# A change to a kernel

A Trainium2 kernel in raw Bass. Each change is traced through the code before it is run; then its result is given, and at the end why.

## The inputs

From the reference program:

~~~python
D_MODEL = 1024
BATCH = 1
SEQ = 512
DEPTH = 1
CHUNK = 64
POOL_WIDTH = D_MODEL // 2
POOL_GROUPS = 4
POOL_GROUP_DIM = POOL_WIDTH // POOL_GROUPS
POOL_WINDOWS = (2, 4, 8, 16)
CONV_WIDTH = D_MODEL // 2
CONV_K = 31
D_FF = 4 * D_MODEL
IN_COLS = POOL_WIDTH + 2 * CONV_WIDTH + 2 * D_MODEL
EPS = 1e-6
NSA_HEADS = 8
NSA_KV_GROUPS = 2
NSA_HPG = NSA_HEADS // NSA_KV_GROUPS
NSA_HEAD_DIM = 64
N_NSA_BRANCH = 3
CMP_LEN = 32
CMP_STRIDE = 16
CMP_HIDDEN = 128
SLC_LEN = 64
SLC_TOPK = 16
WINDOW = 512
Q_BLOCK = 128
FORCE_SCORE = 1.0e4
GLA_HEADS = 4
GLA_DK = 64
GLA_DV = 128
GLA_GATE_RANK = 16
GLA_GATE_TAU = 16.0
GLA_CHUNK = 64
ROPE_THETA = 500000.0
ROPE_DIM = NSA_HEAD_DIM // 4
D_FF_2 = (8 * D_MODEL + 3 * 256 - 1) // (3 * 256) * 256
NEG_INF = -1e30
NSA_Q_COLS = NSA_HEADS * NSA_HEAD_DIM
NSA_KV_COLS = N_NSA_BRANCH * 2 * NSA_KV_GROUPS * NSA_HEAD_DIM
NSA_GATE_COLS = NSA_HEADS * N_NSA_BRANCH
GLA_QK_COLS = GLA_HEADS * GLA_DK
GLA_V_COLS = GLA_HEADS * GLA_DV
def setup_inputs(seed=0):
    out = dict(first_inputs(seed))
    for name, value in second_inputs(seed + 1).items():
        if name != "x":
            out[name + "_2"] = value
    return out
def setup_inputs(seed=0):
    import zlib
    import numpy as np
    out = dict(_drawn_inputs(seed))
    spreads = {}
    factors = {'conv_b': 2.851,
     'conv_ln_b': 5.95,
     'norm_mix_2': 6.48,
     'cmp_pe_k_2': 8.0,
     'cmp_pe_v_2': 38.038,
     'cmp_k_w1_2': 3.97,
     'cmp_k_w2_2': 4.038,
     'gla_gate_b_2': 5.708,
     'gla_norm_2': 8.0,
     'norm_ffn_2': 17.057}
    for name, (base, spread) in spreads.items():
        noise = np.random.default_rng([zlib.crc32(name.encode()), seed]).standard_normal(out[name].shape)
        drawn = base * np.exp(spread * noise) if base else spread * noise
        out[name] = jnp.asarray(drawn.astype(out[name].dtype))
    for name, factor in factors.items():
        out[name] = (out[name] * factor).astype(out[name].dtype)
    return out
~~~

## The kernel

This version passes the check below. Parts that the changes do not touch are left out, as marked.

~~~python
import itertools
import numpy as np
import concourse.bass as bass
from concourse import mybir
from contextlib import ExitStack
P = 128
T = 512
D = 1024
KT = D // P
TT = T // P
POOL_G = 4
CONV_K = 31
# ... lines 13 to 18 left out
GLA_H, GLA_DK, GLA_DV = 4, 64, 128
# ... lines 20 to 40 left out
    def wait(self, eng, back=0):
# ... lines 42 to 77 left out
def build(nc, a, out):
    f32, f32r, bf16 = mybir.dt.float32, mybir.dt.float32r, mybir.dt.bfloat16
    ALU, ACT, AX = mybir.AluOpType, mybir.ActivationFunctionType, mybir.AxisListType
    ADD, SUB, MUL, MAX = ALU.add, ALU.subtract, ALU.mult, ALU.max
    def at(name, shape, dt, kb):
        return nc.alloc_sbuf_tensor_at(name, [P] + shape, dt, offset=16512 + int(kb * KB))
    def f(ap):
        return ap.bitcast(f32)
# ... lines 86 to 142 left out
    def S(name):
        if name not in sems:
            sems[name] = ctx.enter_context(nc.semaphore(name))
        return sems[name]
# ... lines 147 to 163 left out
    N_SLABS = s_at
# ... lines 165 to 206 left out
    A = at("gla_attn", [GLA_H, T], f32, R1 + 16)
# ... lines 208 to 210 left out
    VG = at("v_gla", [TT, GLA_H, GLA_DV], f32, R1 + 40)
# ... lines 212 to 214 left out
    QL, KL = at("q_level", [2, T], f32, R1 + 55), at("k_level", [2, T], f32, R1 + 59)
    QLS, KLS = [at("q_level_even", [2, T], f32, R1), QL], [at("k_level_even", [2, T], f32, R1 + 4), KL]
# ... lines 217 to 221 left out
    ST = at("gla_state", [2, 3, GLA_DV], f32, R1 + 63)
# ... lines 223 to 245 left out
    AHI, ALO = at("ffn_in_hi", [8, 4, T // 2], f32r, R1), at("ffn_in_lo", [8, 4, T // 2], f32r, R1 + 32)
    ASUM = at("ffn_in_sums", [4, 4, T // 2], f32, R1 + 48)
# ... lines 248 to 270 left out
    SCORE = [M[0:2], G[2:4]]
# ... lines 272 to 278 left out
    SIDE = [slice(0, HALF), slice(HALF, T)]
    FFN_ROOT, FFN_RSTD = 5, 3
    SF, N_W = PH["fgate0"][0], 11
    W_SLAB = [PH[f"fgate{w}"][0] - SF for w in range(N_W)]
    W_OF = {W_SLAB[w]: w for w in range(1, N_W)}
    SPLIT_AT = [SF + sum(3 if x in W_OF else 1 for x in range(f_)) for f_ in range(N_SLABS - SF + 1)]
# ... lines 285 to 287 left out
    ORDER = (1, 6, 7, 5, 2, 3, 4)
    JOINS = 8
    U2_AT, U3_AT, U4_AT, C22_AT, C11_AT, C12_AT, C21_AT, SCALED_AT = range(1, 9)
    def done_at(w, p):
        return 7 * (w - 1) + ORDER.index(p) + 1
# ... lines 293 to 300 left out
        before = 16 * sum(PIECES[x] for x in RING_SLABS if x < SF and SLOT[x] == f_ % 3 - 1) if f_ % 3 else 32
# ... lines 302 to 306 left out
    def _(sp):
        for t in range(TT):
            sp.dma_start(XTOK[:, t, :], a["x"][0, t * P:(t + 1) * P, :]).then_inc(S(f"x_loaded{t}"), 16)
        def load(s, pieces):
# ... lines 311 to 319 left out
            if s in PREV:
                sp.wait_ge(S("lo_done"), PREV[s] + 1)
# ... lines 322 to 391 left out
        def ffn_load(f_, pieces):
            if f_ == 0:
                sp.wait_ge(S("block_full"), BLOCKS_BEFORE[PH["wout"][0]])
            elif f_ == 1:
                sp.wait_ge(S("lo_done"), PH["wout"][0] + 4)
# ... lines 397 to 402 left out
        def gate_up_load(w):
            for n, src in enumerate((w_g, w_u)):
                f_ = W_SLAB[w] + n
# ... lines 406 to 424 left out
    def _(pe):
# ... lines 426 to 436 left out
        def slab(s, hi, lo, kts=range(KT), ready=None):
            pe.wait_ge(S("lo_done"), s + 1)
# ... lines 439 to 444 left out
        def first_slab(s, blocks, hi_base, lo_base):
# ... lines 446 to 449 left out
            for w in (hi_of, lo_of):
                if w is lo_of:
                    pe.wait_ge(S("lo_done"), s + 1)
# ... lines 453 to 471 left out
        def mean_rows(src, start, stop, bank=M[0]):
# ... lines 473 to 508 left out
        pe.wait_ge(S("lo_done"), s + 1)
# ... lines 510 to 524 left out
        def half_depth(name, j, hi, lo, first=0, count=4):
            s0, _, b0, _ = PH[name]
            pe.wait_ge(S("lo_done"), s0 + j + 1)
# ... lines 528 to 572 left out
        def half_spread(half, bank):
            rows = slice(64 * half, 64 * half + 64)
# ... lines 575 to 578 left out
        pe.wait_ge(S("lo_done"), PH["wo"][0] + 4)
# ... lines 580 to 591 left out
        def first_up():
            s, m = PH["up0"][0], PH["up0"][2]
            pe.wait_ge(S("lo_done"), s + 2)
# ... lines 595 to 637 left out
        pe.wait_ge(S("lo_done"), PH["down3"][0] + 4)
# ... lines 639 to 660 left out
        def first_in():
            blocks = [(s0, 0, m0), (s0 + 1, 0, m0 + 1), (s0 + 1, P, m0 + 2)]
            pe.wait_ge(S("lo_done"), s0 + 2)
# ... lines 664 to 696 left out
        pe.wait_ge(S("lo_done"), s0 + 3)
# ... lines 698 to 704 left out
        for j in range(2):
            rows = slice(32 * j, 32 * j + 32)
# ... lines 707 to 723 left out
        def level(l):
# ... lines 725 to 730 left out
            for j in range(2):
                banks = take(2 * j), take(2 * j + 1)
                last = TT // 2 - 1 if l < LEVELS else TT - 1
                for c in range(last + 1):
                    cs = slice(c * P, (c + 1) * P)
                    for q in range(2):
                        rows = slice(GLA_DK * q, GLA_DK * q + GLA_DK)
                        keys = KG_TURNED[rows, j, c // 2, :] if l == LEVELS and c % 2 else kl[rows, j, cs]
                        mm = nc.tensor.matmul(banks[q][:, cs], keys, ql[rows, j, cs], start=True, stop=True)
                        if c == last:
                            mm.then_inc(S("level_full"), 1)
        def half(j, b, inside=None, at_kt=0):
            s = s0 + j
            m = BLOCKS_BEFORE[s] + b
            if b == 0:
                pe.wait_ge(S("lo_done"), s + 1)
            gemm(s, m, range(KT), P * b, h(HHI), h(HLO), lambda n: inside() if inside and n == at_kt else None)
        def v_branch(i):
            pe.wait_ge(*evac_at(BLOCKS_BEFORE[s0 + 7] + 3 + 2 * i))
            to_tokens(VS[i], take(0), "vb_T")
        def gate_block(x):
            half(12 + x // 2, x % 2)
        for k in range(8):
            if k in (4, 6):
                half(7 + k // 2, 0, lambda: v_branch(k // 2 - 2), 4)
            elif k < LEVELS:
                half(7 + k // 2, k % 2)
            if k < LEVELS:
                level(k)
        half(10, 1, lambda: level(LEVELS), 2)
        pe.wait_ge(S("kl_ready"), 2 * LEVELS + 2)
        for j in range(2):
            to_tokens(KL[:, j, :], take(j), "k_T")
        half(11, 0)
        misc[0].wait(pe)
        misc[1].wait(pe)
        for j in range(2):
            bank = take(2 + j)
            for c in range(3):
                for q in range(2):
                    hd = 2 * j + q
                    mm = nc.tensor.matmul(bank[q * 64:q * 64 + 64, c * P:(c + 1) * P], KTOK[:, c, hd * 64:hd * 64 + 64],
                                          VG[:, c, hd, :], start=True, stop=True)
            mm.then_inc(S("update_full"), 1)
        half(11, 1)
        misc[2].wait(pe)
        misc[3].wait(pe)
        pe.wait_ge(S("ql_ready"), 2 * LEVELS + 2)
        for j in range(2):
            banks = take(2 * j), take(2 * j + 1)
# ... lines 781 to 793 stand in the diff
            pe.wait_ge(S("gla_sq_ready"), hd + 1)
            bank = take(0) if hd == 0 else bank
            nc.tensor.matmul(bank[32 * hd:32 * hd + 32, :], INV[128][:, 0:32], SQH[hd], start=True, stop=True).then_inc(S("gla_mean"), 1)
        gate_block(2)
        pe.wait_ge(S("gla_rstd"), 1)
        for hd in range(GLA_H):
            nc.tensor.matmul(take((hd + 1) % 4)[:], ONE32[32 * hd:32 * hd + 32, :], RS4[32 * hd:32 * hd + 32, :],
                             start=True, stop=True).then_inc(S("gla_rstd_full"), 1)
        gate_block(3)
        pe.wait_ge(*evac_at(BLOCKS_BEFORE[s0 + 11] + 1))
        gate_block(4)
        pe.wait_ge(S("cmp_loaded"), 16 * 4)
        pe.wait_ge(S("gpsimd_step"), WINDOWS_DONE)
        bank = take(2)
        for j in range(16):
            for kv in range(2):
                mm = nc.tensor.matmul(bank[64 * kv:64 * kv + 64, 0:P], ZP[:, kv, j, :], W1[kv][:, j, :], start=j == 0, stop=j == 15)
        mm.then_inc(S("hidden_full"), 1)
        gate_block(5)
        def gate_part(x, first, last):
            s = s0 + 12 + x // 2
            m, b = BLOCKS_BEFORE[s] + x % 2, x % 2
            if first == 0:
                pe.wait_ge(S("lo_done"), s + 1)
                pe.wait_ge(evac[m % 4], m // 4 + 1)
            for n in range(first, last):
                w, y = ((hi_of, HHI), (hi_of, HLO), (lo_of, HHI))[n % 3]
                mm = nc.tensor.matmul(G[m % 4][:], w(s)[:, n // 3, P * b:P * b + P], y[:, n // 3, :], start=n == 0, stop=n == 23)
            if last == 24:
                mm.then_inc(S("block_full"), 1)
        misc[2].wait(pe)
        nc.tensor.transpose(take(3)[:, 0:P], HX[:], IDENT[:]).then_inc(S("hidden_T"), 1)
        gate_part(6, 0, 8)
        misc[3].wait(pe)
        bank = take(0)
        for g in range(2):
            mm = nc.tensor.matmul(bank[64 * g:64 * g + 64, 0:N_CMP], W2[0][:], HXT[:, g, 0:N_CMP], start=True, stop=True)
        mm.then_inc(S("kc_full"), 1)
        bank = take(1)
# ... lines 833 to 838 left out
        banks = take(2), take(3)
        for g in range(2):
            nc.tensor.matmul(banks[g][:].rearrange("p (t h n) -> p t h n", h=4, n=32), IDENTB[:],
                             CMPMB[:].unsqueeze(2).broadcast_to([P, TT, 4, 32]), start=True, stop=False)
        for t in range(TT):
            for q in range(4):
                o = P * t + 32 * q
                for g in range(2):
                    mm = nc.tensor.matmul(banks[g][:, o:o + N_CMP], QR[64 * g:64 * g + 64, q, t * P:(t + 1) * P],
# ... lines 848 to 860 left out
        def gate_matmuls(first, last):
            for x in range(first, last):
                bl, kt, n = x // 24, x % 24 // 3, x % 3
                m, s = mM + bl, sM + bl // 2
                if x % 48 == 0:
                    pe.wait_ge(S("lo_done"), s + 1)
# ... lines 867 to 878 left out
        def scores(step):
            t, i, q = step // 8, step % 8 // 4, step % 4
            banks, w = SCORE[step % 2], t * P
            if step >= 2:
                pe.wait_ge(S("exp_done"), 2 * step - 2)
            for g in range(2):
                rows = slice(64 * g, 64 * g + 64)
                nc.tensor.matmul(banks[g][:, 0:w + P], QT[rows, q, w:w + P], KR[rows, i, 0:w + P],
# ... lines 887 to 934 left out
        for j in range(4):
            pe.wait_ge(S("lo_done"), s0 + j + 1)
# ... lines 937 to 943 left out
        def right_of(t, tsum, p, pair):
            if p in (5, 6, 4):
                return tsum[:, (5, 6, 4).index(p), pair, :]
            c0 = P * (p in (7, 3))
            return t[:, 2 * pair + (p in (2, 3)), c0:c0 + P]
        def product(w, p):
            f_ = W_SLAB[w]
            pe.wait_ge(S("lo_done"), SPLIT_AT[f_] + PART_OF[p])
            n = done_at(w, p) - 5
            if n >= 0:
                pe.wait_ge(*p_read(n // 7 + 1, ORDER[n % 7]))
            bank, a_ = p_bank(w, p), LEFT_OF[p]
            for pair in range(4):
                hi = right_of(FHI_[f_ % 2], FSUMH[w % 2], p, pair)
                lo = right_of(FLO_[f_ % 3], FSUML[w % 2], p, pair)
                for n, (w_, x) in enumerate(((hi, AHI), (hi, ALO), (lo, AHI))):
                    mm = nc.tensor.matmul(bank[:, 0:HALF], w_, x[:, a_, pair, :], start=pair == 0 and n == 0,
                                          stop=pair == 3 and n == 2)
            mm.then_inc(S("products"), 1)
        def up_block(w, b, between=lambda k: None):
            f_, m = W_SLAB[w] + 1, PH[f"fup{w}"][2] + b
            if b == 0:
                pe.wait_ge(S("lo_done"), SPLIT_AT[f_] + 1)
            pe.wait_ge(evac[m % 4], m // 4 + 1)
            for k in range(KT):
                between(k)
                a_ = 2 * (k % 2)
                for n, (w_, x) in enumerate(((FHI_[f_ % 2], AHI), (FHI_[f_ % 2], ALO), (FLO_[f_ % 3], AHI))):
# ... lines 972 to 974 left out
        def down_block(c, j, b):
            f_ = PH[f"fdown_{c}"][0] - SF + j
            m = PH[f"fdown_{c}"][2] + 4 * j + b
            if b == 0:
                pe.wait_ge(S("lo_done"), SPLIT_AT[f_] + 1)
# ... lines 980 to 984 left out
                for n, (w, x) in enumerate(((FHI_[f_ % 2], ACTH), (FHI_[f_ % 2], ACTL), (FLO_[f_ % 3], ACTH))):
                    mm = nc.tensor.matmul(G[m % 4][:], wide(w)[:, k, P * b:P * b + P], x[:, e, :],
                                          start=k == 0 and n == 0, stop=k == 3 and n == 2)
            mm.then_inc(S("block_full"), 1)
        def last_down(j, b, first, last):
            f_, m = PH["fdown2"][0] - SF + j, PH["fdown2"][2] + 2 * j + b
            if first == 0:
                pe.wait_ge(S("lo_done"), SPLIT_AT[f_] + 1)
                pe.wait_ge(evac[m % 4], m // 4 + 1)
            for n in range(first, last):
                k, (w, x) = n // 3, ((FHI_[f_ % 2], ACTH), (FHI_[f_ % 2], ACTL), (FLO_[f_ % 3], ACTH))[n % 3]
                if j == 0 and n % 3 == 0:
                    pe.wait_ge(S("hlo_ready"), fbase + 16 + k + 1)
                mm = nc.tensor.matmul(G[m % 4][:], w[:, k, P * b:P * b + P], x[:, k, :], start=n == 0, stop=n == 17)
            if last == 18:
                mm.then_inc(S("block_full"), 1)
        def tile(t, k):
            return t[:, 2 * (k % 2):2 * (k % 2) + 2, k // 2, :]
        def first_gate(b, k):
            m = PH["fgate0"][2] + b
            for n, (w_, x) in enumerate(((FHI_[0], AHI), (FHI_[0], ALO), (FLO_[0], AHI))):
                mm = nc.tensor.matmul(G[m % 4][:].rearrange("p (a n) -> p a n", n=HALF), w_[:, k, P * b:P * b + P], tile(x, k),
                                      start=k == 0 and n == 0, stop=k == KT - 1 and n == 2)
            return mm
        pe.wait_ge(S("lo_done"), SPLIT_AT[0] + 1)
        for b in range(2):
            pe.wait_ge(evac[(PH["fgate0"][2] + b) % 4], (PH["fgate0"][2] + b) // 4 + 1)
            for k in range(KT - 1):
                pe.wait_ge(S("ffn_in_lo"), k + 1)
                first_gate(b, k)
        pe.wait_ge(S("ffn_in_lo"), KT)
        for b in range(2):
            first_gate(b, KT - 1).then_inc(S("block_full"), 1)
        pe.wait_ge(S("sq_added"), 3 * KT)
        mean_rows(SQA[:], True, False)
        pe.wait_ge(S("ysq_ready"), 2 * KT)
        mean_rows(SQ[1][:], False, True).then_inc(S("mean_ready"), 1)
        up_block(0, 0, lambda k: spread_rstd(M[1], FFN_ROOT) if k == 3 else None)
        up_block(0, 1)
        for w in range(1, N_W):
            for p in ORDER:
                product(w, p)
            for b in range(2):
                up_block(w, b)
            if w in LAST_W[0:4]:
                for j in range(2):
                    for b in range(4):
                        down_block(LAST_W.index(w), j, b)
        last_down(0, 0, 0, 12)
        last_down(0, 1, 0, 12)
        last_down(0, 0, 12, 18)
        last_down(0, 1, 12, 18)
        for j in (1, 2):
            for b in range(2):
                last_down(j, b, 0, 18)
        E_SLAB = N_SLABS - 1 - SF
        def end_block(q):
            half, b = q // 2, q % 2
            pe.wait_ge(evac[(END + q) % 4], (END + q) // 4 + 1)
            cols = slice(half * HALF, (half + 1) * HALF)
            for k in range(6):
                for n, (w, x) in enumerate(((FHI_[E_SLAB % 2], ACTH), (FHI_[E_SLAB % 2], ACTL), (FLO_[E_SLAB % 3], ACTH))):
                    mm = nc.tensor.matmul(GE[q][:, 0:HALF], w[:, k, P * b:P * b + P], x[:, k, cols],
                                          start=k == 0 and n == 0, stop=k == 5 and n == 2)
            mm.then_inc(S("block_full"), 1)
        def end_mean(half, src, start, stop):
            for t in range(2):
                tok = slice((2 * half + t) * P, (2 * half + t + 1) * P)
                mm = nc.tensor.matmul(MEAN_BANKS[half][:, t:t + 1], src[:, tok], INV[1024][:, 0:1],
                                      start=start and t == 0, stop=stop and t == 1)
            return mm
        def out_cols(t, ks):
            for k in ks:
                mm = nc.tensor.transpose(OUT_BANKS[2 * t + k // 4][:, (k % 4) * P:(k % 4 + 1) * P], XG[:, k, t * P:(t + 1) * P], IDENT[:])
            if k % 4 == 3:
                mm.then_inc(S("out_T"), 1)
        pe.wait_ge(S("lo_done"), SPLIT_AT[E_SLAB] + 1)
        for q in range(3):
            end_block(q)
        pe.wait_ge(S("x_gained"), KT + 6)
        pe.wait_ge(S("end_gained"), 2)
# ... lines 1066 to 1091 left out
    def _(act):
# ... lines 1093 to 1205 left out
        for k in range(KT):
# ... lines 1207 to 1215 left out
            cols = SIDE[0] if k >= 6 else slice(0, T)
# ... lines 1217 to 1251 left out
        nc.scalar.activation(RSTD[:], M[2][:], ACT.Copy).then_inc(S("mlp_rstd"), 1)
# ... lines 1253 to 1280 left out
        for k in range(KT):
# ... lines 1282 to 1291 left out
            cols = SIDE[0] if k >= 6 else slice(0, T)
# ... lines 1293 to 1322 left out
        nc.scalar.activation(RSTD[:], M[2][:], ACT.Copy).then_inc(S("mlp_rstd"), 1)
# ... lines 1324 to 1339 left out
        for j in range(2):
            act.wait_ge(read[2 + j], 1)
            same.inc(A_(SQ[j][:], QL[:, j, :], ACT.Abs))
# ... lines 1343 to 1354 left out
        def v_out(hd):
            act.wait_ge(S("v_T"), hd + 1)
            A_(VG[:, :, hd, :], M[hd][:].rearrange("p (c d) -> p c d", d=P), ACT.Copy).then_inc(read[hd], 1)
# ... lines 1358 to 1421 left out
        act.wait_ge(S("gla_out_full"), 4)
# ... lines 1423 to 1510 left out
        def hi_space(f_):
            if f_ == 0:
                act.wait_ge(S("lo_done"), PH["wout"][0] + 3)
# ... lines 1514 to 1517 left out
        def even_hi(f_):
            hi_space(f_)
            act.wait_ge(S("summed"), 2 * W_OF[f_] - 1)
            A_(upper(FHI_[f_ % 2], 0), upper(FRAW[f_ % 3], 0), ACT.Copy).then_inc(S("hi_done"), 1)
        def sums_hi(f_):
            act.wait_ge(S("summed"), 2 * W_OF[f_])
            A_(FSUMH[W_OF[f_] % 2][:], FSUM[W_OF[f_] % 2][:], ACT.Copy).then_inc(S("hi_done"), 1)
        def odd_hi(f_):
            A_(upper(FHI_[f_ % 2], 1), upper(FRAW[f_ % 3], 1), ACT.Copy).then_inc(S("hi_done"), 1)
        def down_hi(f_):
            if f_ < N_SLABS - SF:
                hi_space(f_)
                act.wait_ge(*ffn_raw_full(f_))
                A_(part(FHI_[f_ % 2], SF + f_), part(FRAW[f_ % 3], SF + f_), ACT.Copy).then_inc(S("hi_done"), 1)
        def gained(tile):
            if tile >= 2:
                act.wait_ge(S("ffn_in_part"), tile // 2)
            A_(XGN[:, tile % 2, :], XT[:, tile, :], ACT.Copy, scale=col("norm_ffn_2", tile)).then_inc(S("x_gained"), 1)
        def input_sums_hi(pair):
            act.wait_ge(S("ffn_in_part"), pair + 1)
            A_(AHI[:, 4:8, pair, :], ASUM[:, :, pair, :], ACT.Copy).then_inc(S("ffn_in_hi"), 1)
        for k in range(KT):
            if k in (0, 2, 4):
                split_hi(s0 + k // 2 + 1)
            if k == 6:
                down_hi(0)
            if k == KT - 1:
                A_(TMP16[:, 0:1], EPSB[:], ACT.Sqrt)
                down_hi(1)
            act.wait_ge(*evac_at(b0 + k))
            A_(AHI[:, 2 * (k % 2):2 * (k % 2) + 2, k // 2, :], XT[:, k, :].rearrange("p (a n) -> p a n", n=HALF), ACT.Copy,
               scale=col("norm_ffn_2", k)).then_inc(S("ffn_in_hi"), 1)
            last(k, b0 + k, 0)
            if k in (2, 4):
                gained(k - 2)
                gained(k - 1)
            if k in (3, 5):
                input_sums_hi((k - 3) // 2)
# ... lines 1556 to 1563 stand in the diff
                act.wait_ge(S("joined"), JOINS * (w - 2) + C11_AT)
            A_(JP1[:], p_bank(w, 1)[:, 0:HALF], ACT.Copy).then_inc(S("copied"), 1)
        def gate_tanh(w, b):
            act.wait_ge(S("joined"), JOINS * (w - 1) + SCALED_AT)
            A_(SQ[b][:], FGATE[:, b, :], ACT.Tanh, scale=0.5).then_inc(S("ffn_tanh"), 1)
        def act_hi(w, b):
            act.wait_ge(*evac_at(PH[f"fup{w}"][2] + b))
            A_(ACTH[:, (2 * w + b) % KT, :], FUP[:, b, :], ACT.Copy, scale=0.5).then_inc(S("fhi_ready"), 1)
# ... lines 1572 to 1583 stand in the diff
            f_ = W_SLAB[w]
            down_hi(f_ + 1)
            copy_p1(w)
            if w - 1 not in LAST_W:
                act_hi(w - 1, 1)
            if f_ + 2 in W_OF:
                even_hi(f_ + 2)
                sums_hi(f_ + 2)
            else:
                down_hi(f_ + 2)
            gate_tanh(w, 0)
            gate_tanh(w, 1)
            if f_ + 2 in W_OF:
                odd_hi(f_ + 2)
            act_hi(w, 0)
            if w in LAST_W[0:4]:
                down_hi(f_ + 3)
                act_hi(w, 1)
                even_hi(f_ + 4)
                sums_hi(f_ + 4)
                odd_hi(f_ + 4)
        act_hi(N_W - 1, 1)
        s0, _, b0, _ = PH["fdown2"]
        last = x_square(3 * KT)
        for k in range(6):
            if k % 2 == 0:
                down_hi(s0 - SF + k // 2 + 1)
            last(k, b0 + k, 0)
            A_(XG[:, k, :], XT[:, k, :], ACT.Copy, scale=col("norm_final_2", k)).then_inc(S("x_gained"), 1)
        A_(TMP16[:, 0:1], EPSB[:], ACT.Sqrt)
        def end_square(q):
            act.wait_ge(*evac_at(END + q))
            cols = slice(q // 2 * HALF, (q // 2 + 1) * HALF)
            A_(SQE[:, q % 2, cols], XT[:, 6 + q % 2, cols], ACT.Square).then_inc(S("end_squared"), 1)
        def end_root(half):
            act.wait_ge(S("mean_ready"), 7 + half)
# ... lines 1620 to 1634 left out
    def _(dve):
        V = nc.vector
# ... lines 1637 to 1644 left out
        def split_lo(s):
            if s < N_SLABS:
                dve.wait_ge(S("hi_done"), s + 1)
                V.tensor_tensor(part(lo_of(s), s), part(raw_of(s), s), f(part(hi_of(s), s)), SUB).then_inc(S("lo_done"), SLABS_AT[s])
# ... lines 1649 to 1697 left out
        dve.wait_ge(S("lo_done"), 1)
        for k in range(KT):
            dve.wait_ge(S("hhi_ready"), k + 1)
            V.tensor_tensor(HLO[:, k, :], HN[:, k, :], f(HHI[:, k, :]), SUB).then_inc(S("hlo_ready"), 1)
# ... lines 1702 to 1739 left out
        def pooled(g):
            dve.wait_ge(S("window_summed"), g + 1)
            total, u, w = S2[g % 2], UP[g % 2], 2 << g
            V.scalar_tensor_tensor(PLD[:, g, 16:T], total[:, 32:16 + T], 1.0 / w, u[:, 32:16 + T], MUL, SUB)
# ... lines 1744 to 1747 left out
            V.tensor_tensor(PLD[:, g, 0:16], TMP16[:], u[:, 16:32], SUB).then_inc(S("pooled_ready"), 1)
# ... lines 1749 to 1779 left out
        for g in range(POOL_G):
            dve.wait_ge(S("pool_hi_ready"), g + 1)
            V.scalar_tensor_tensor(PLO[:, g, :], M[g][:], col("pool_scale", g), f(PHI[:, g, :]), MUL, SUB).then_inc(S("pool_lo_ready"), 1)
# ... lines 1783 to 1785 left out
        for c in range(CC):
            V.tensor_tensor(CV[:, c, :], CV[:, c, :], M[0][:], SUB).then_inc(S("centred"), 1)
# ... lines 1788 to 1805 left out
        for c in range(CC):
            dve.wait_ge(S("ln_tanh"), c + 1)
            V.scalar_tensor_tensor(CV[:, c, :], SQ[c % 2][:], 1.0, CV[:, c, :], ADD, MUL).then_inc(S("silu_ready"), 1)
            if c:
                dve.wait_ge(S("chi_ready"), c)
                V.scalar_tensor_tensor(CLO[:, c - 1, :], CV[:, c - 1, :], 0.5, f(CHI[:, c - 1, :]), MUL, SUB).then_inc(S("clo_ready"), 1)
# ... lines 1812 to 1814 left out
        V.scalar_tensor_tensor(CLO[:, CC - 1, :], CV[:, CC - 1, :], 0.5, f(CHI[:, CC - 1, :]), MUL, SUB).then_inc(S("clo_ready"), 1)
# ... lines 1816 to 1819 left out
        def merged_lo(k):
            dve.wait_ge(S("hhi_ready"), KT + k + 1)
            V.scalar_tensor_tensor(HLO[:, k, :], HS[k % 2][:], 0.5, f(HHI[:, k, :]), MUL, SUB).then_inc(S("hlo_ready"), 1)
# ... lines 1823 to 1829 left out
        def merge(name, hi_base, scale):
            s0, n, b0, bps = PH[name]
            for i in range(n // 2):
                for j in range(2):
# ... lines 1834 to 1841 left out
                    for q in range(2):
                        k = 2 * j + q
                        dve.wait_ge(S("hhi_ready"), hi_base + k + 1 + 4 * i)
                        V.scalar_tensor_tensor(HLO[:, k + 4 * i, :], HS[k % 2][:], scale, f(HHI[:, k + 4 * i, :]), MUL, SUB).then_inc(S("hlo_ready"), 1)
# ... lines 1846 to 1848 left out
        for j in range(4):
            if j == 3:
                for i in range(2):
                    s = PH["up0"][0] + 1 + i
                    dve.wait_ge(S("early_hi"), i + 1)
                    V.tensor_tensor(lo_of(s)[:], raw_of(s)[:], f(hi_of(s)[:]), SUB)
# ... lines 1855 to 1886 left out
        for k in range(KT):
            dve.wait_ge(S("hhi_ready"), 2 * KT + k + 1)
            V.scalar_tensor_tensor(HLO[:, k, :], XT[:, k, :], col("norm_mlp_pre", k), f(HHI[:, k, :]), MUL, SUB).then_inc(S("hlo_ready"), 1)
        scaled[0] += KT
        invert_rows(2)
        dve.wait_ge(S("mlp_rstd"), 1)
        def up_evac(ch):
            def evacuate(j, m, i):
# ... lines 1895 to 1898 left out
                V.tensor_tensor(FLO[ch % 2][:, j + 4 * i, :], FF[j % 2][:], f(FHI[ch % 2][:, j + 4 * i, :]), SUB).then_inc(S("hlo_ready"), 1)
# ... lines 1900 to 1913 left out
        for k in range(6):
            if k % 2 == 0:
                split_lo(s0 + k // 2 + 1)
            if k == 4:
                dve.wait_ge(S("early_hi"), 3)
                for lo, raw, hi in zip(small_groups(SMW, 16), small_groups(SMRAW, 0), small_groups(SMW, 0)):
                    V.tensor_tensor(lo, raw, f(hi), SUB)
# ... lines 1921 to 1954 left out
        for k in range(KT):
            dve.wait_ge(S("u_hi_ready"), k + 1)
            V.scalar_tensor_tensor(ULO[:, k, :], XT[:, k, :], col("norm_mix_2", k), f(UHI[:, k, :]), MUL, SUB).then_inc(S("u_lo_ready"), 1)
# ... lines 1958 to 1961 left out
        dve.wait_ge(S("mlp_rstd"), 2)
# ... lines 1963 to 1970 left out
        for k in range(KT):
            dve.wait_ge(S("hhi_ready"), 3 * KT + k + 1)
            V.tensor_tensor(HLO[:, k, :], HN[:, k, :], f(HHI[:, k, :]), SUB).then_inc(S("hlo_ready"), 1)
# ... lines 1974 to 1980 left out
        for j in range(2):
            dve.wait_ge(S("decay_in"), j + 1)
            V.tensor_scalar(QL[:, j, :], M[2 + j][:], col("gla_gate_b_2", j), None, ADD).then_inc(read[2 + j], 1)
# ... lines 1984 to 1987 left out
        for j in range(2):
            dve.wait_ge(S("softplus_ready"), j + 1)
            step.inc(V.scalar_tensor_tensor(QL[:, j, :], QL[:, j, :], 0.0, HS[j][:], ALU.min, SUB))
            step.wait(dve)
            V.tensor_tensor_scan(CUM[:, j, :], RESET[:], QL[:, j, :], 0.0, MUL, ADD).then_inc(S("cum_ready"), 1)
# ... lines 1993 to 1998 left out
        def distance(l):
            n = P >> l if l < LEVELS else P
            at_ = n // 2 - 1 if l < LEVELS else P - 1
            for j in range(2):
# ... lines 2003 to 2006 left out
                V.tensor_tensor(chunks(HS[j][:], n), c, c[:, :, at_:at_ + 1].broadcast_to([P, T // n, n]), SUB).then_inc(S("dd_ready"), 1)
# ... lines 2008 to 2015 left out
        def pick(l):
            for hd in range(GLA_H):
                dve.wait_ge(S("level_full"), 4 * l + hd + 1)
                if l < LEVELS:
                    h = 64 >> l
                    late = A[:, hd, :].rearrange("p (r b x) -> p r b x", r=2, x=2 * h)[:, :, :, h:2 * h]
                    mask = LEVM[:, l, :].rearrange("p (b x) -> p b x", x=h).unsqueeze(1).broadcast_to([P, 2, P // h, h])
                    V.copy_predicated(late, mask, M[hd][:, 0:T // 2].rearrange("p (r b x) -> p r b x", r=2, x=h)).then_inc(read[hd], 1)
                else:
                    for odd in range(2):
                        mask = (LEVM[:, l, ::-1] if odd else LEVM[:, l, :]).unsqueeze(1).broadcast_to([P, 2, P])
                        ins = V.copy_predicated(chunks(A[:, hd, :])[:, odd:TT:2, :], mask, chunks(M[hd][:])[:, odd:TT:2, :])
# ... lines 2028 to 2047 left out
        for j in range(2):
            dve.wait_ge(S("q_decay"), j + 1)
            V.tensor_tensor(QL[:, j, :], QG[:, j, :], SQ[j][:], MUL).then_inc(S("ql_ready"), 1)
        split(12)
        dve.wait_ge(S("chunk_decay"), 2)
        for j in range(2):
            dve.wait_ge(S("update_full"), j + 1)
            u = M[2 + j]
            step.inc(V.tensor_copy(ST[:, j, 0, :], u[:, 0:P]))
            step.wait(dve)
            step.inc(V.scalar_tensor_tensor(ST[:, j, 1, :], ST[:, j, 0, :], EL[:, j, 1:2], u[:, P:2 * P], MUL, ADD))
            step.wait(dve)
            V.scalar_tensor_tensor(ST[:, j, 2, :], ST[:, j, 1, :], EL[:, j, 2:3], u[:, 2 * P:3 * P], MUL, ADD).then_inc(read[2 + j], 1)
# ... lines 2061 to 2101 left out
        for hd in range(GLA_H):
            dve.wait_ge(S("ob_hi_ready"), hd + 1)
            V.scalar_tensor_tensor(OBLO[:, hd, :], OSB[:, hd, :], 0.5, f(OBHI[:, hd, :]), MUL, SUB).then_inc(S("ob_lo_ready"), 1)
        for g in range(2):
# ... lines 2106 to 2112 left out
            V.tensor_tensor(PC[:, :, 4 * g:4 * g + 4, :], x, mx.unsqueeze(3).broadcast_to([P, TT, 4, 32]), SUB).then_inc(read[2 + g], 1)
# ... lines 2114 to 2150 left out
        def oa_lo(t):
            dve.wait_ge(S("oa_hi_ready"), t + 1)
            cols = slice(t * P, (t + 1) * P)
            V.tensor_tensor(OALO[:, :, cols], M[3][:].rearrange("p (q n) -> p q n", n=P), f(OAHI[:, :, cols]), SUB).then_inc(S("oa_lo_ready"), 1)
# ... lines 2155 to 2159 left out
            if s + 1 < STEPS:
                factor(s + 1)
            if s and s % 8 == 0:
                oa_lo(s // 8 - 1)
            probs_copy(s, 1)
            if s + 2 < STEPS:
                row_max(s + 2)
        oa_lo(TT - 1)
        dve.wait_ge(S("lo_done"), PH["branch2"][0] + 1)
        merge("branch2", 4 * KT, 0.5)
        def add_to_x(j, m, i):
            full(m, i, 4)
            x = XT[:, j + 4 * i, :]
            V.tensor_tensor(x, x, G[m % 4][:], ADD).then_inc(evac[m % 4], 1)
        def even_lo(f_):
            dve.wait_ge(S("hi_done"), SPLIT_AT[f_] + 1)
            V.tensor_tensor(upper(FLO_[f_ % 3], 0), upper(FRAW[f_ % 3], 0), f(upper(FHI_[f_ % 2], 0)), SUB).then_inc(S("lo_done"), 1)
        def sums_lo(f_):
            dve.wait_ge(S("hi_done"), SPLIT_AT[f_] + 2)
            V.tensor_tensor(FSUML[W_OF[f_] % 2][:], FSUM[W_OF[f_] % 2][:], f(FSUMH[W_OF[f_] % 2][:]), SUB).then_inc(S("lo_done"), 1)
        def odd_lo(f_):
            dve.wait_ge(S("hi_done"), SPLIT_AT[f_] + 3)
            V.tensor_tensor(upper(FLO_[f_ % 3], 1), upper(FRAW[f_ % 3], 1), f(upper(FHI_[f_ % 2], 1)), SUB).then_inc(S("lo_done"), 1)
        def down_lo(f_):
            if f_ < N_SLABS - SF:
                dve.wait_ge(S("hi_done"), SPLIT_AT[f_] + 1)
                V.tensor_tensor(part(FLO_[f_ % 3], SF + f_), part(FRAW[f_ % 3], SF + f_), f(part(FHI_[f_ % 2], SF + f_)), SUB).then_inc(S("lo_done"), 1)
        X11, X12, X21, X22 = (XGN[:, b, SIDE[half]] for half in range(2) for b in range(2))
        def input_sums(pair):
            dve.wait_ge(S("x_gained"), 2 * pair + 2)
            s1, s2, s3, s4 = (ASUM[:, n, pair, :] for n in range(4))
            step.inc(V.tensor_tensor(s1, X21, X22, ADD))
            V.tensor_tensor(s3, X11, X21, SUB)
            step.wait(dve)
            step.inc(V.tensor_tensor(s2, s1, X11, SUB))
            step.wait(dve)
            V.tensor_tensor(s4, X12, s2, SUB).then_inc(S("ffn_in_part"), 1)
        def input_sums_lo(pair):
            dve.wait_ge(S("ffn_in_hi"), SUMS_HI_AT[pair])
            V.tensor_tensor(ALO[:, 4:8, pair, :], ASUM[:, :, pair, :], f(AHI[:, 4:8, pair, :]), SUB)
        def ffn_in_lo(k):
            dve.wait_ge(S("ffn_in_hi"), TILE_HI_AT[k])
            a_ = slice(2 * (k % 2), 2 * (k % 2) + 2)
            V.scalar_tensor_tensor(ALO[:, a_, k // 2, :], XT[:, k, :].rearrange("p (a n) -> p a n", n=HALF), col("norm_ffn_2", k),
                                   f(AHI[:, a_, k // 2, :]), MUL, SUB).then_inc(S("ffn_in_lo"), 1)
        s0, _, b0, _ = PH["wout"]
        for k in range(KT):
            if k:
                ffn_in_lo(k - 1)
            if k in (0, 2, 4):
                split_lo(s0 + k // 2 + 1)
            if k == 6:
                down_lo(0)
            if k == KT - 1:
                down_lo(1)
            add_to_x(k, b0 + k, 0)
            if k in (3, 5):
                input_sums((k - 3) // 2)
            if k in (4, 6):
                input_sums_lo((k - 4) // 2)
        ffn_in_lo(KT - 1)
        input_sums(2)
        invert_rows(FFN_ROOT)
        fbase = H2 + 2 * KT
        def join(w, p, out_, added):
            dve.wait_ge(S("products"), done_at(w, p))
            V.tensor_tensor(out_, added, p_bank(w, p)[:, 0:HALF], ADD).then_inc(S("joined"), 1)
        def join_u2(w):
            dve.wait_ge(S("copied"), w)
            join(w, 6, JU2[:], JP1[:])
        def join_u3(w):
            dve.wait_ge(S("joined"), JOINS * (w - 1) + U2_AT)
            join(w, 7, JU3[:], JU2[:])
        def join_u4_c22(w):
            join(w, 5, JU4[:], JU2[:])
            dve.wait_ge(S("joined"), JOINS * (w - 1) + U3_AT)
            join(w, 5, FGATE[:, 1, SIDE[1]], JU3[:])
        def join_c11(w):
            join(w, 2, FGATE[:, 0, SIDE[0]], JP1[:])
        def join_c12(w):
            dve.wait_ge(S("joined"), JOINS * (w - 1) + U4_AT)
            join(w, 3, FGATE[:, 1, SIDE[0]], JU4[:])
        def join_c21(w):
            join(w, 4, FGATE[:, 0, SIDE[1]], JU3[:])
        def scale(w):
            dve.wait_ge(S("joined"), JOINS * (w - 1) + C21_AT)
            for b in range(2):
                ins = V.tensor_tensor(FGATE[:, b, :], FGATE[:, b, :], RSTD[:], MUL)
            ins.then_inc(S("joined"), 1)
        def silu(w, b):
            dve.wait_ge(S("ffn_tanh"), 2 * w + b + 1)
            step.inc(V.scalar_tensor_tensor(FGATE[:, b, :], SQ[b][:], 1.0, FGATE[:, b, :], ADD, MUL))
            step.wait(dve)
            step.inc(V.tensor_tensor(FGATE[:, b, :], FGATE[:, b, :], RSTD[:], MUL))
        def gated(w, b):
            m = PH[f"fup{w}"][2] + b
            full(m)
            step.wait(dve)
            V.tensor_tensor(FUP[:, b, :], FGATE[:, b, :], G[m % 4][:], MUL).then_inc(evac[m % 4], 1)
        def act_lo(w, b):
            tile = 2 * w + b
            dve.wait_ge(S("fhi_ready"), F2 + tile + 1)
            V.scalar_tensor_tensor(ACTL[:, tile % KT, :], FUP[:, b, :], 0.5, f(ACTH[:, tile % KT, :]), MUL, SUB).then_inc(S("hlo_ready"), 1)
        def up_lo(f_, half):
            dve.wait_ge(S("hi_done"), SPLIT_AT[f_] + 1)
# ... lines 2265 to 2282 stand in the diff
            f_, open_ = W_SLAB[w], w - 1 not in LAST_W
            if open_:
                gated(w - 1, 1)
                act_lo(w - 1, 0)
            up_lo(f_ + 1, 0)
            join_u2(w)
            up_lo(f_ + 1, 1)
            join_u3(w)
            if open_:
                act_lo(w - 1, 1)
            join_u4_c22(w)
            join_c11(w)
            join_c12(w)
            join_c21(w)
            scale(w)
            if f_ + 2 in W_OF:
                even_lo(f_ + 2)
                sums_lo(f_ + 2)
                odd_lo(f_ + 2)
            else:
                down_lo(f_ + 2)
            silu(w, 0)
            silu(w, 1)
            gated(w, 0)
            if w in LAST_W[0:4]:
                b0 = PH[f"fdown_{LAST_W.index(w)}"][2]
                gated(w, 1)
                act_lo(w, 0)
                down_lo(f_ + 3)
                add_to_x(0, b0, 0)
                act_lo(w, 1)
                add_to_x(1, b0 + 1, 0)
                add_to_x(2, b0 + 2, 0)
                add_to_x(3, b0 + 3, 0)
                even_lo(f_ + 4)
                add_to_x(4, b0 + 4, 0)
                sums_lo(f_ + 4)
# ... lines 2320 to 2331 left out
        def end_add(q):
            full(END + q)
            k, cols = 6 + q % 2, slice(q // 2 * HALF, (q // 2 + 1) * HALF)
# ... lines 2335 to 2350 left out
    def _(pool):
# ... lines 2352 to 2371 left out
        for k in range(KT):
            ins = Q.tensor_tensor(lo_of(0)[:, k, :], raw_of(0)[:, k, :], f(hi_of(0)[:, k, :]), SUB)
        ins.then_inc(S("lo_done"), 1)
# ... lines 2375 to 2394 left out
        def add_squares(n, mean_at, ready):
            pool.wait_ge(S("mean_ready"), mean_at)
            Q.memset(SQA[:], 0.0).then_inc(S("sq_added"), 1)
            for j in range(KT - 1 if n < 3 else KT - 2):
                pool.wait_ge(*ready(j))
                pool.wait_ge(S("sq_added"), KT * n + 1 + j)
                cols = SIDE[0] if n < 2 and j == KT - 2 else slice(0, T)
# ... lines 2402 to 2413 left out
        Q.memset(A[:], 0.0).then_inc(S("gpsimd_prepared"), 1)
# ... lines 2415 to 2441 left out
        pool.wait_ge(S("gla_out_full"), GLA_H)
# ... lines 2443 to 2456 left out
        pool.wait_ge(S("cos_ready"), 2)
        pe0 = ROW0["cmp_pe_k_2"]
        PE_COLS = PV[:, pe0:pe0 + 32].rearrange("p (k j) -> p k j", j=16)
        for i in range(2):
            gstep.inc(Q.tensor_copy(PES[64 * i:64 * i + 64], PE_COLS[64 - 64 * i:128 - 64 * i]))
            gstep.wait(pool)
        gstep.inc(Q.memset(ZP[:].rearrange("p k j (g n) -> p (k j g) n", n=32)[:, :, N_CMP:32], 0.0))
        for kv in range(2):
            pool.wait_ge(*evac_at(mk + kv))
            for g in range(2):
                rows = slice(64 * g, 64 * g + 64)
                sub = RAWC[rows, kv, :].rearrange("p (n j h) -> p h j n", j=8, h=2)
                for h in range(2):
                    pe_cols = (PE_COLS if g == h else PES)[rows, kv, :]
                    for jj in range(2):
                        gstep.wait(pool)
                        gstep.inc(Q.tensor_tensor(ZP[64 * h:64 * h + 64, kv, 8 * jj:8 * jj + 8, 32 * g:32 * g + N_CMP],
                                              sub[:, h, :, jj:jj + N_CMP],
                                              pe_cols[:, 8 * jj:8 * jj + 8].unsqueeze(2).broadcast_to([64, 8, N_CMP]), ADD))
        assert gstep.n == WINDOWS_DONE
        gstep.wait(pool)
        for n in range(2, 6):
            cos_part(n)
        Q.memset(VBD[:], 0.0).then_inc(S("gpsimd_prepared"), 1)
        sM = PH["merge_a"][0]
        def merge_split_lo(s):
            pool.wait_ge(S("hi_done"), s + 1)
            pool.wait_ge(S("lo_done"), s)
            for k in range(0, KT, 2):
                ins = Q.tensor_tensor(lo_of(s)[:, k:k + 2, :], raw_of(s)[:, k:k + 2, :], f(hi_of(s)[:, k:k + 2, :]), SUB)
            ins.then_inc(S("lo_done"), 1)
        for j in range(1, 5):
            merge_split_lo(sM + j)
        merge_sum("branch2", KT, H2 + KT)
        add_squares(2, 5, lambda j: (S("ysq_ready"), KT + j + 1))
        def weight_sums(w):
# ... lines 2493 to 2499 stand in the diff
            gstep.wait(pool)
            Q.tensor_tensor(b12, b22, b12, SUB).then_inc(S("summed"), 1)
            gstep.inc(Q.tensor_tensor(t[:, 1, :, :], b22, t[:, 0, :, :], SUB))
            gstep.wait(pool)
            Q.tensor_tensor(t[:, 2, :, :], b21, t[:, 1, :, :], SUB).then_inc(S("summed"), 1)
        for w in range(1, N_W):
            weight_sums(w)
        add_squares(3, 6, lambda j: (S("ysq_ready"), 2 * KT + j + 1))
        for b in range(2):
            pool.wait_ge(S("end_squared"), b + 1)
            pool.wait_ge(S("sq_added"), 4 * KT - 1 + b)
            Q.tensor_tensor(SQA[:, 0:HALF], SQA[:, 0:HALF], SQE[:, b, 0:HALF], ADD).then_inc(S("sq_added"), 1)
    ctx.close()
_CONSTS = constants()
_OUT = (1, T, D)
def kernel(**inputs):
    import concourse.bacc as _bacc
    from concourse import mybir as _mybir
    from concourse.bass_utils import run_bass_kernel_spmd as _run
    nc = _bacc.Bacc("TRN2", target_bir_lowering=False, num_devices=1)
    arrays = {name: np.ascontiguousarray(v) for name, v in inputs.items()}
    rows = np.concatenate([np.asarray(inputs[name]).reshape(-1, P) for name, _ in ROWS])
    conv_rows = np.asarray(inputs["conv_w"])[0].reshape(CONV_K * CC, P)
    setup = np.zeros((P, 3, P), np.float32)
    setup[:, 0], setup[:len(rows), 1], setup[:len(conv_rows), 2] = np.eye(P), rows, conv_rows
    arrays["setup"] = setup.reshape(P, -1)
    arrays.update(_CONSTS)
    aps = {}
    for name, v in arrays.items():
        aps[name] = nc.dram_tensor(f"in_{name}", v.shape, _mybir.dt.from_np(v.dtype), kind="ExternalInput").ap()
    out = nc.dram_tensor("out", _OUT, _mybir.dt.float32, kind="ExternalOutput").ap()
    build(nc, aps, out)
    r = _run(nc, [{f"in_{name}": v for name, v in arrays.items()}], core_ids=[0])
    return r.results[0]["out"]
~~~

## The check

Each version is built for the chip and then run in the instruction-level simulator with its race detector on. The run must end, and the outputs must be finite and agree with the reference within bounds. A version can fail by a data race, a semaphore race, a deadlock, NaN or inf, wrong values, a read of memory that it has not written, or a refusal by the build. The simulator fills memory that was never written with NaN and refuses most reads of bytes that still belong to an earlier tile.

## Change 1, to the kernel above

~~~diff
--- before.py
+++ after.py
@@ -781,13 +781,14 @@
             for c in range(TT):
                 cs = slice(c * P, (c + 1) * P)
                 for q in range(2):
-                    mm = nc.tensor.matmul(banks[q][:, cs], VG[:, c, 2 * j + q, :], A[:, 2 * j + q, cs], start=True, stop=c == 0)
+                    nc.tensor.matmul(banks[q][:, cs], VG[:, c, 2 * j + q, :], A[:, 2 * j + q, cs], start=c == 0, stop=False)
+            for c in range(1, TT):
+                cs = slice(c * P, (c + 1) * P)
                 for q in range(2):
-                    if c:
-                        mm = nc.tensor.matmul(banks[q][:, cs], ST[64 * q:64 * q + 64, j, c - 1, :], QL[64 * q:64 * q + 64, j, cs],
-                                              start=False, stop=True)
-                        if c == TT - 1:
-                            mm.then_inc(S("gla_out_full"), 1)
+                    mm = nc.tensor.matmul(banks[q][:, cs], ST[64 * q:64 * q + 64, j, c - 1, :], QL[64 * q:64 * q + 64, j, cs],
+                                          start=False, stop=c == TT - 1)
+                    if c == TT - 1:
+                        mm.then_inc(S("gla_out_full"), 1)
         gate_block(0)
         gate_block(1)
         for hd in range(GLA_H):
@@ -1556,8 +1557,14 @@
         gained(4)
         gained(5)
         root_of_rows(6, FFN_ROOT)
+        even_hi(2)
+        input_sums_hi(2)
+        gained(6)
+        gained(7)
+        sums_hi(2)
         act.wait_ge(S("rstd_spread"), FFN_ROOT)
         A_(RSTD[:], M[1][:], ACT.Copy).then_inc(S("mlp_rstd"), 1)
+        input_sums_hi(3)
         def copy_p1(w):
             act.wait_ge(S("products"), done_at(w, 1))
             if w > 1:
@@ -1572,12 +1579,6 @@
         for b in range(2):
             act.wait_ge(*evac_at(PH["fgate0"][2] + b))
             A_(SQ[b][:], FGATE[:, b, :], ACT.Tanh, scale=0.5).then_inc(S("ffn_tanh"), 1)
-            input_sums_hi(2 + b)
-            if b == 0:
-                gained(6)
-                gained(7)
-        even_hi(2)
-        sums_hi(2)
         odd_hi(2)
         act_hi(0, 0)
         for w in range(1, N_W):
@@ -2265,18 +2266,18 @@
             ins = V.tensor_tensor(upper(FLO_[f_ % 3], half), upper(FRAW[f_ % 3], half), f(upper(FHI_[f_ % 2], half)), SUB)
             if half:
                 ins.then_inc(S("lo_done"), 1)
+        even_lo(2)
+        input_sums_lo(2)
+        input_sums(3)
+        sums_lo(2)
         dve.wait_ge(S("mlp_rstd"), FFN_RSTD)
         for b in range(2):
             m = PH["fgate0"][2] + b
             full(m)
             V.tensor_tensor(FGATE[:, b, :], G[m % 4][:], RSTD[:], MUL).then_inc(evac[m % 4], 1)
-        input_sums_lo(2)
-        input_sums(3)
         input_sums_lo(3)
         silu(0, 0)
         silu(0, 1)
-        even_lo(2)
-        sums_lo(2)
         odd_lo(2)
         gated(0, 0)
         for w in range(1, N_W):
@@ -2493,7 +2494,7 @@
             f_ = W_SLAB[w]
             pool.wait_ge(*ffn_raw_full(f_))
             if w == 2:
-                pool.wait_ge(S("lo_done"), SPLIT_AT[W_SLAB[1]] + 1)
+                pool.wait_ge(S("ffn_in_part"), 4)
             raw, t = FRAW[f_ % 3], FSUM[w % 2]
             b11, b12, b21, b22 = (raw[:, k:KT:2, c:c + P] for k in range(2) for c in (0, P))
             gstep.inc(Q.tensor_tensor(t[:, 0, :, :], b12, b11, SUB))
~~~

### Trace

1. The diff, hunk by hunk.
 - PE, GLA output: each of `banks[q]` takes four intra-chunk matmuls (`start=c == 0`), then three state matmuls with `start=False`. `gla_out_full` stays on c == 3.
 - ACT: `even_hi(2)`, `input_sums_hi(2)`, `gained(6)`, `gained(7)`, `sums_hi(2)` move ahead of the `RSTD` copy out of `M[1]`, and `input_sums_hi(3)` sits right after that copy.
 - ACT: the same calls are removed from the tanh loop and from before `odd_hi(2)`.
 - DVE: `even_lo(2)`, `input_sums_lo(2)`, `input_sums(3)`, `sums_lo(2)` move ahead of the `mlp_rstd` wait. `input_sums_lo(3)` stays after the gate evacuation.
 - Pool: for w == 2 the wait on `lo_done` becomes `ffn_in_part` >= 4.

2. Hunk 1, flags. Do the c = 1..3 matmuls with `start=False` add to stale data? The output is 128 partitions (GLA_DV), so all quadrants. The c = 0 matmul has `start=True`, and the Trainium skill's PSUM page says this clears the bits of the whole 2 KiB bank. Columns 128..511 then have clear bits, so c = 1, 2, 3 overwrite and set them. The state matmuls for c = 1, 2, 3 find set bits and add. Column block 0 gets no state term, as before. The values agree with the old order.

3. Hunk 1, counts. Per j, q = 0 and q = 1 at c = 3 each increment `gla_out_full`, so 4 over both j, matching `act.wait_ge(S("gla_out_full"), 4)`. Inputs A, VG, ST and QL are read after the same waits. `stop` has no effect on the hardware by that page. This hunk raises no fault.

4. Counter order on ACT. `hi_done` still gets even, sums, odd of slab 2 in that order; `ffn_in_hi` gets pair 2 then pair 3; `x_gained` reaches 7 and 8. No threshold shifts. On DVE, `lo_done` still gets even, sums, odd, and `ffn_in_part` reaches 4 at `input_sums(3)`.

5. Is there a cycle? ACT `even_hi(2)` needs `summed` >= 1 from Pool's `weight_sums(1)`, plus `hi_space(2)`, whose branch is left out. `FHI_[0]` was last read by `first_gate`, which PE completes before `mean_ready`, already needed by `root_of_rows`. ACT `input_sums_hi(2)` needs `ffn_in_part` >= 3, given by DVE `input_sums(2)` ahead of `invert_rows`. DVE `even_lo(2)` needs `even_hi(2)`; `input_sums_lo(2)` needs `input_sums_hi(2)`; `input_sums(3)` needs `gained(7)`; `sums_lo(2)` needs `sums_hi(2)`. All four suppliers precede ACT's wait for `rstd_spread`. That spread comes from `up_block(0, 0)` at k == 3, which needs slab 1, older evacuations and DVE's `invert_rows(FFN_ROOT)`, issued ahead of the moved calls. The printed lines show no cycle.

6. XGN and Pool. `gained(6)` overwrites `XGN[:, 0]` after `ffn_in_part` >= 3, so after `input_sums(2)` read it. For w == 2 Pool writes `FSUM[0]`, whose address is left out. The old wait stood behind `input_sums(3)`; the new one names that operation's own increment. That replacement holds for readers of XGN.

7. What else did the old place of `even_lo(2)` order? Old DVE order: `mlp_rstd` wait, gate evacuation, `input_sums_lo(2)`, `input_sums(3)`, `input_sums_lo(3)`, silu, `even_lo(2)`, `sums_lo(2)`, `odd_lo(2)`. Any PE wait for slab 2's `lo_done` therefore also covered ALO's sum tiles and, through `dve.wait_ge(S("ffn_in_hi"), SUMS_HI_AT[pair])`, the AHI sum tiles. PE has no other wait for those of pairs 2 and 3: `product` is printed whole, with `pe.wait_ge(S("lo_done"), SPLIT_AT[f_] + PART_OF[p])` and a `p_read` wait only for n >= 0.

8. First products by hand, w = 1, f_ = 2. ORDER is 1, 6, 7, 5, 2, 3, 4, so `done_at` is 1, 2, 3, 4 for p = 1, 6, 7, 5, and n = -4, -3, -2, -1. None of them waits for `p_read`. `right_of` gives FSUMH/FSUML for p = 6 and 5; `sums_lo(2)` makes the second `lo_done` increment of the slab. `PART_OF` is left out, but p = 6 needs the even/sums parts, not the odd one, which fits 2. p = 7 reads column block P of the even tiles, in the first part.

9. Left operands. `LEFT_OF` is left out too. The sums are s1 = X21 + X22, s2 = s1 - X11, s3 = X11 - X21, s4 = X12 - s2. The Pool sums t0 = b12 - b11, t1 = b22 - t0 and b12 := b22 - b12 pair with s1, s2 and s3, which is the Winograd form; so p = 5, 6, 7 take AHI/ALO tiles 4, 5, 6. The loop `for pair in range(4)` reaches pair 3 and reads `AHI[:, 4:7, 3, :]` and `ALO[:, 4:7, 3, :]`.

10. Are those bytes ordered now? Their writers are `input_sums_hi(3)` on ACT, after the RSTD copy, and `input_sums_lo(3)` on DVE, after `mlp_rstd` and both gate evacuations. `sums_lo(2)` is issued before the `mlp_rstd` wait, so `lo_done` = SPLIT_AT[2] + 2 says nothing about either. `input_sums_lo(3)` carries no increment of its own; the next `lo_done` after it is `odd_lo(2)`. The PE instructions between are `up_block(0, 0)` and `up_block(0, 1)`, which wait for slab 1 and for evacuations of blocks four earlier, not for fgate0's. Nothing orders product(1, 6) behind the pair 3 writes. ASUM at R1 + 48 shares bytes with ALO's tiles 4..7 (R1 + 32 plus 16 KiB), so the unsplit sum may be there when PE reads.

11. The same loss on the PSUM side. ACT reads `M[1]` for RSTD. In the old order that read came before any slab 2 `lo_done`, through `mlp_rstd`. Now `even_lo(2)` is ahead of it, so product(1, 1) and the next three may write their banks before that copy ends. `p_bank` is left out, so which product lands on `M[1]` is not shown; the AHI/ALO finding does not depend on it.

12. Could timing hide it? PE runs the rest of `up_block(0, 0)`, all of `up_block(0, 1)` and product(1, 1) first, several microseconds, so values may well come out right. A happens-before detector still sees write and read with no semaphore path.

13. Weighing. The PSUM regrouping, the counters and Pool's new wait hold on the printed lines. The forecast is a data race, first on the pair 3 sum tiles of AHI/ALO between ACT/DVE and product(1, 6), with a possible second on `M[1]`. The remaining doubt is `PART_OF[6]`, which would have to be 3 to cover the tiles.

Verdict before the run: it fails with a data race (chance of passing: 8 in 100).

### Result

The version failed with a data race.

~~~text
PsumBankConflict: PSUM bank conflict (core 0): PE WRITE(misc1) and the earlier Activation READ(misc1) both use PSUM bank 5, partitions 0-31, and nothing orders them: the earlier instruction is Activation instruction #607 and engine PE is only synchronized with Activation instructions through #606.
Prior Instruction I-10171 : ACT Activation wait:S[rstd_spread]>=5 out=[dt.float32@rstd_80_set:[[512, 128], [1, 512]]] in=[dt.float32@misc1_set:[[512, 128], [1, 512]], 0, 1, 0] func=ActivationFunctionType.Copy  update:S[mlp_rstd]++1
Current Instruction I-6647 :  PE Matmult wait:S[lo_done]>=86 out=[dt.float32@misc1_set:[[512, 128], [1, 256]]] in=[dt.float32r@ffn_in_hi_192_set+5120:[[8192, 128], [1, 256]], dt.float32r@ffn_sums_hi1_208_set+512:[[1536, 128], [1, 128]]] start_tensor_calc=True stop_tensor_calc=False tile_size=(128, 128) tile_position=(0, 0) 
~~~

## Trying a fix

Step 11 found it; step 10 names its twin. Bank 5 is `M[1]`: ACT #607 is the `RSTD` copy, and PE's write is `product(1, 6)` (`AHI` offset 5120 = tile 5, pair 0), past `lo_done` 86. One signal from `input_sums_lo(3)` orders both.

~~~diff
--- before.py
+++ after.py
@@ -951,4 +951,6 @@
             f_ = W_SLAB[w]
             pe.wait_ge(S("lo_done"), SPLIT_AT[f_] + PART_OF[p])
+            if w == 1 and p == 6:
+                pe.wait_ge(S("ffn_in_part"), 5)
             n = done_at(w, p) - 5
             if n >= 0:
@@ -2198,5 +2200,7 @@
         def input_sums_lo(pair):
             dve.wait_ge(S("ffn_in_hi"), SUMS_HI_AT[pair])
-            V.tensor_tensor(ALO[:, 4:8, pair, :], ASUM[:, :, pair, :], f(AHI[:, 4:8, pair, :]), SUB)
+            ins = V.tensor_tensor(ALO[:, 4:8, pair, :], ASUM[:, :, pair, :], f(AHI[:, 4:8, pair, :]), SUB)
+            if pair == 3:
+                ins.then_inc(S("ffn_in_part"), 1)
         def ffn_in_lo(k):
             dve.wait_ge(S("ffn_in_hi"), TILE_HI_AT[k])
~~~

The fifth `ffn_in_part` increment follows DVE's waits for `mlp_rstd` and `SUMS_HI_AT[3]`, so it covers the `M[1]` read and both pair 3 writes. The printed waits need at most 4, and this increment comes after the fourth through ACT. Its suppliers need only PE work issued before `product(1, 6)`, so no cycle shows. Doubt remains over hidden banks and Pool's earlier write of `FSUM[0]`, whose address is left out. Chance of passing: 82 in 100.

The patched version passed the check.

The run confirms the two edits together; neither was tested alone, and the patched version was not run on a chip. It is a cure: the fifth `ffn_in_part` increment follows DVE's waits for the `RSTD` copy and for `input_sums_hi(3)`. The early splits and `product(1, 1)` stay. Given up is the overlap of pairs 0 to 2 of `product(1, 6)` with the pair 3 split and with the two gate evacuations that DVE issues before it. Only the order after the `RSTD` copy is needed for the bank; the order after the pair 3 split is needed from pair 3 on.

## Why change 1 failed

The rule comes from the message and the Trainium skill's PSUM page: two engines on one bank and quadrant must be ordered. Before the change, ACT issued the copy, and DVE its `mlp_rstd` wait, ahead of the slab 2 splits, so slab 2's `lo_done` covered the read of `M[1]` and, through DVE's queue, the sum tiles.

On a chip, an overlap would raise `PSUM_COLLISION` and corrupt the read of RSTD, by that page. Whether timing would make them overlap is not run.

The trace in hindsight. Step 7 decided it: moving `even_lo(2)` and `sums_lo(2)` stripped what slab 2's `lo_done` used to cover. Step 11 had the reported pair.

Step 13 ranked it wrongly: "first on the pair 3 sum tiles". The report came at pair 0 of the same `product(1, 6)`, before its pair 3 reads.

Steps 8, 9, 11 and 13 leaned on the left-out `PART_OF`, `LEFT_OF` and `p_bank`. The message settles the bank and the left tile for p = 6, and closes the `PART_OF[6]` doubt.

The pair 3 race follows from the printed code and what the message settles, but was not reported. The patched version orders it with `pe.wait_ge(S("ffn_in_part"), 5)`. Step 12's duration is an estimate.

To carry over. When a producer's increment is moved earlier on its queue, list every operation it used to follow and no longer does, on other engines too, PSUM reads included. For each, check that something else still orders the consumer behind it wherever the two conflict over the same bytes or the same PSUM bank and quadrant.
